# One hybrid layer: pooling and gated linear recurrence mixer, then squared-ReLU MLP

A Trainium2 kernel in Tile, and a series of changes to it. Each change is traced through the code, then its result is given.

The kernel keeps the activations that enter dense products transposed in SBUF and forms every dense product on TensorE as three matmuls over a high and a low part of each operand, made by `split` or `split_xt` on ScalarE and VectorE. `load_w` streams each dense weight block through a ring of slots, in the first phase two for `raw` and four each for `whi` and `wlo`. The first phase builds V for heads 0 and 1 and q, f and k for head 0, then runs six recurrence heads by a pairwise-level scheme while the generator `beside` feeds the next head's projections to TensorE. The second phase applies the output projection, the squared-ReLU MLP in eight groups and the final norm. Tile derives all semaphores from the accesses, and PSUM results pass through the tags `dense`, `score` and `misc`, whose slots are taken in code order.

## The reference

~~~python
import math
import jax, jax.numpy as jnp
from jax import lax
import numpy as np
D_MODEL = 1024
BATCH = 1
SEQ = 1024
DEPTH = 1
D_MIX = D_MODEL
POOL_WINDOWS = (2, 4, 8, 16)
POOL_GROUPS = len(POOL_WINDOWS)
POOL_CH = 64
POOL_WIDTH = POOL_GROUPS * POOL_CH
MAX_WIN = max(POOL_WINDOWS)
HGRN_WIDTH = D_MIX - POOL_WIDTH
HGRN_HEAD_DIM = 128
HGRN_HEADS = HGRN_WIDTH // HGRN_HEAD_DIM
CHUNK = 64
D_FF = 4 * D_MODEL
RMS_EPS = 1e-5
IN_WIDTH = POOL_WIDTH + 4 * HGRN_WIDTH
kernel_name = "hymba_pool_hgrn2_hybrid"
def rms_norm(x, g, eps=RMS_EPS):
    xf = x.astype(jnp.float32)
    y = xf * lax.rsqrt(jnp.mean(xf * xf, axis=-1, keepdims=True) + eps)
    return (y * g.astype(jnp.float32)).astype(x.dtype)
def pool_mixer(u, w, scale):
    B, S, _ = u.shape
    uf = u.astype(jnp.float32)
    c = jnp.cumsum(uf, axis=1)
    cp = jnp.pad(c, ((0, 0), (MAX_WIN, 0), (0, 0)))
    t = jnp.arange(S)
    groups = []
    for gi, win in enumerate(POOL_WINDOWS):
        lo, hi = gi * POOL_CH, (gi + 1) * POOL_CH
        win_sum = c[:, :, lo:hi] - cp[:, MAX_WIN - win:MAX_WIN - win + S, lo:hi]
        cnt = jnp.minimum(t + 1, win).astype(jnp.float32)[None, :, None]
        groups.append(win_sum / cnt - uf[:, :, lo:hi])
    p = jnp.stack(groups, axis=2)
    y = jnp.einsum('bsgc,gcd->bsgd', p, w.astype(jnp.float32)).reshape(B, S, POOL_WIDTH)
    return (y * scale.astype(jnp.float32)).astype(u.dtype)
def _to_chunks(t, B, S):
    return t.reshape(B, S // CHUNK, CHUNK, HGRN_HEADS, HGRN_HEAD_DIM).transpose(1, 0, 3, 2, 4)
def hgrn2_mixer(q_raw, f_raw, i_raw, g_raw, lb, norm_g):
    B, S, _ = q_raw.shape
    z = f_raw.astype(jnp.float32)
    lbf = lb.astype(jnp.float32)
    log_f = jnp.logaddexp(jnp.log(lbf), jnp.log1p(-lbf) + jax.nn.log_sigmoid(z))
    k = (1.0 - lbf) * jax.nn.sigmoid(-z)
    q = jax.nn.silu(q_raw.astype(jnp.float32))
    v = i_raw.astype(jnp.float32)
    qc, kc, vc, fc = (_to_chunks(a, B, S) for a in (q, k, v, log_f))
    causal = jnp.tril(jnp.ones((CHUNK, CHUNK), dtype=bool))[None, None, :, :, None]
    def chunk_step(state, inp):
        qb, kb, vb, lfb = inp
        b = jnp.cumsum(lfb, axis=2)
        diff = jnp.where(causal, b[:, :, :, None, :] - b[:, :, None, :, :], -jnp.inf)
        scores = jnp.einsum('bhtk,bhsk,bhtsk->bhts', qb, kb, jnp.exp(diff))
        o = (jnp.einsum('bhts,bhsv->bhtv', scores, vb)
             + jnp.einsum('bhtk,bhkv->bhtv', qb * jnp.exp(b), state))
        b_last = b[:, :, -1:, :]
        new_state = (jnp.exp(b_last[:, :, 0, :])[..., None] * state
                     + jnp.einsum('bhsk,bhsv->bhkv', kb * jnp.exp(b_last - b), vb))
        return new_state, o
    s0 = jnp.zeros((B, HGRN_HEADS, HGRN_HEAD_DIM, HGRN_HEAD_DIM), jnp.float32)
    _, o = lax.scan(chunk_step, s0, (qc, kc, vc, fc))
    o = o.transpose(1, 0, 3, 2, 4).reshape(B, S, HGRN_HEADS, HGRN_HEAD_DIM)
    o = o * lax.rsqrt(jnp.mean(o * o, axis=-1, keepdims=True) + RMS_EPS)
    o = o.reshape(B, S, HGRN_WIDTH) * norm_g.astype(jnp.float32)
    o = o * jax.nn.silu(g_raw.astype(jnp.float32))
    return o.astype(q_raw.dtype)
def setup_inputs(seed: int = 0) -> dict:
    key = jax.random.key(seed)
    ks = jax.random.split(key, 12)
    f32 = jnp.float32
    x = jax.random.normal(ks[0], (BATCH, SEQ, D_MODEL), f32)
    norm_mix_g = 1.0 + 0.05 * jax.random.normal(ks[1], (DEPTH, D_MODEL), f32)
    w_in = jax.random.normal(ks[2], (DEPTH, D_MODEL, IN_WIDTH), f32) * D_MODEL ** -0.5
    pool_w = jax.random.normal(ks[3], (DEPTH, POOL_GROUPS, POOL_CH, POOL_CH), f32) * POOL_CH ** -0.5
    pool_scale = 1.0 + 0.1 * jax.random.normal(ks[4], (DEPTH, POOL_WIDTH), f32)
    hgrn_lb_logits = 0.5 * jax.random.normal(ks[5], (DEPTH, HGRN_WIDTH), f32)
    hgrn_norm_g = 1.0 + 0.05 * jax.random.normal(ks[6], (DEPTH, HGRN_WIDTH), f32)
    w_out = jax.random.normal(ks[7], (DEPTH, D_MIX, D_MODEL), f32) * D_MIX ** -0.5
    norm_mlp_g = 1.0 + 0.05 * jax.random.normal(ks[8], (DEPTH, D_MODEL), f32)
    w_up = jax.random.normal(ks[9], (DEPTH, D_MODEL, D_FF), f32) * D_MODEL ** -0.5
    w_down = jax.random.normal(ks[10], (DEPTH, D_FF, D_MODEL), f32) * D_FF ** -0.5
    final_norm_g = 1.0 + 0.05 * jax.random.normal(ks[11], (D_MODEL,), f32)
    return {"x": x, "norm_mix_g": norm_mix_g, "w_in": w_in, "pool_w": pool_w,
            "pool_scale": pool_scale, "hgrn_lb_logits": hgrn_lb_logits,
            "hgrn_norm_g": hgrn_norm_g, "w_out": w_out, "norm_mlp_g": norm_mlp_g,
            "w_up": w_up, "w_down": w_down, "final_norm_g": final_norm_g}
def reference(x, norm_mix_g, w_in, pool_w, pool_scale, hgrn_lb_logits, hgrn_norm_g,
              w_out, norm_mlp_g, w_up, w_down, final_norm_g):
    lb_cum = jnp.cumsum(jax.nn.softmax(hgrn_lb_logits.astype(jnp.float32), axis=0), axis=0)
    lower_bounds = lb_cum - lb_cum[0:1]
    splits = [POOL_WIDTH + j * HGRN_WIDTH for j in range(4)]
    for l in range(DEPTH):
        h = rms_norm(x, norm_mix_g[l])
        u = h @ w_in[l]
        u_pool, q_raw, f_raw, i_raw, g_raw = jnp.split(u, splits, axis=-1)
        y_pool = pool_mixer(u_pool, pool_w[l], pool_scale[l])
        y_hgrn = hgrn2_mixer(q_raw, f_raw, i_raw, g_raw, lower_bounds[l], hgrn_norm_g[l])
        x = x + jnp.concatenate([y_pool, y_hgrn], axis=-1) @ w_out[l]
        h2 = rms_norm(x, norm_mlp_g[l])
        x = x + jnp.square(jax.nn.relu(h2 @ w_up[l])) @ w_down[l]
    return rms_norm(x, final_norm_g)
_drawn_inputs = setup_inputs
def setup_inputs(seed=0):
    import zlib
    import numpy as np
    out = dict(_drawn_inputs(seed))
    spreads = {}
    factors = {}
    for name, (base, spread) in spreads.items():
        noise = np.random.default_rng([zlib.crc32(name.encode()), seed]).standard_normal(out[name].shape)
        drawn = base * np.exp(spread * noise) if base else spread * noise
        out[name] = __import__('jax').numpy.asarray(drawn.astype(out[name].dtype))
    for name, factor in factors.items():
        out[name] = (out[name] * factor).astype(out[name].dtype)
    return out
~~~

## The kernel

This version passes the check below.

~~~python
from contextlib import ExitStack
import numpy as np
import concourse.bass as bass
import concourse.tile as tile
from concourse import mybir
from concourse.masks import make_identity
from concourse._compat import with_exitstack
F32 = mybir.dt.float32
F32R = mybir.dt.float32r
BF16 = mybir.dt.bfloat16
U8 = mybir.dt.uint8
AF = mybir.ActivationFunctionType
ALU = mybir.AluOpType
P = 128
S = 1024
D = 1024
NT = S // P
KT = D // P
POOL_W = 256
HW = 768
NH = 6
D_FF = 4096
EPS = 1e-5
WINDOWS = (2, 4, 8, 16)
PAD = 16
MIXED_AT = 3
LAGS = {"start": 9, "near": (3, 0), "level": 4, "64": 2, "keys": 3, "updates": 2, "output": 4}
WARM_UP = 14
MIX_ORDER = (2, 3, 4, 5, 6, 0, 1, 7)
LEVELS = (1, 2, 4, 8, 16, 32)
FF_GROUP = 4
N_GROUPS = D_FF // (P * FF_GROUP)
def storage_tile(chunk):
    return chunk // 2 + chunk % 2 * (NT // 2)
def storage_rows():
    order = np.empty((NT, P), np.int64)
    for c in range(NT):
        chunk = np.arange(c * P, (c + 1) * P)
        order[storage_tile(c)] = chunk[::-1] if c % 2 else chunk
    return order.reshape(S)
@with_exitstack
def kernel_body(
    ctx: ExitStack,
    tc: tile.TileContext,
    x: bass.AP,
    x_t: bass.AP,
    norm_mix_g: bass.AP,
    w_in: bass.AP,
    pool_w: bass.AP,
    pool_scale: bass.AP,
    hgrn_lb_logits: bass.AP,
    hgrn_norm_g: bass.AP,
    w_out: bass.AP,
    norm_mlp_g: bass.AP,
    w_up: bass.AP,
    w_down: bass.AP,
    final_norm_g: bass.AP,
    masks_in: bass.AP,
    pool_const: bass.AP,
    out: bass.AP,
):
    nc = tc.nc
    pe, act, dve, pool = nc.tensor, nc.scalar, nc.vector, nc.gpsimd
    const = ctx.enter_context(tc.tile_pool(name="const", bufs=1))
    big = ctx.enter_context(tc.tile_pool(name="big", bufs=4))
    psd = ctx.enter_context(tc.tile_pool(name="psd", bufs=3, space=bass.MemoryType.PSUM))
    pss = ctx.enter_context(tc.tile_pool(name="pss", bufs=2, space=bass.MemoryType.PSUM))
    psm = ctx.enter_context(tc.tile_pool(name="psm", bufs=3, space=bass.MemoryType.PSUM))
    def dense_ps(name):
        return psd.tile([P, 512], F32, tag="dense", name=name)
    def score_ps(name):
        return pss.tile([P, 512], F32, tag="score", name=name)
    def misc_ps(name):
        return psm.tile([P, 512], F32, tag="misc", name=name)
    ident = const.tile([P, P], F32, name="ident")
    make_identity(nc, ident)
    dmask = const.tile([P, 32], U8, name="dmask")
    lmask = const.tile([P, len(LEVELS) * 2, NT // 2, 32], U8, name="lmask")
    ones = const.tile([P, 32], F32, name="ones")
    pconst = const.tile([P, 2, PAD + 1], F32, name="pconst")
    nhalf = const.tile([P, NT], F32, name="nhalf")
    pool.memset(nhalf, -0.5)
    junk = const.tile([P, 512], BF16, name="junk")
    g1 = const.tile([P, KT], F32, name="g1")
    pscale = const.tile([P, 2], F32, name="pscale")
    hg = const.tile([P, NH], F32, name="hg")
    lbl = const.tile([P, NH], F32, name="lbl")
    lb = const.tile([P, NH], F32, name="lb")
    om = const.tile([P, NH], F32, name="om")
    pw = const.tile([P, 2, P], F32, name="pw")
    def bcast_row(row, name):
        t = const.tile([P, D], F32, tag="gb", name=name)
        nc.sync.dma_start(t, row.partition_broadcast(P))
        return t
    def split(hi, lo, src):
        act.copy(hi, src)
        dve.tensor_tensor(out=lo, in0=src, in1=hi.bitcast(F32), op=ALU.subtract)
    def mm3(ps, lhs, rhs, start, stop):
        (lh, ll), (rh, rl) = lhs, rhs
        pe.matmul(ps, lh, rh, start=start, stop=False)
        pe.matmul(ps, lh, rl, start=False, stop=False)
        pe.matmul(ps, ll, rh, start=False, stop=stop)
    def rstd_of(ss, n, width, small, name):
        ms = small.tile([P, n], F32, tag="ms", name=f"ms_{name}")
        dve.tensor_scalar(ms, ss, 1.0 / width, EPS, op0=ALU.mult, op1=ALU.add)
        r = small.tile([P, n], F32, tag="rstd", name=f"rstd_{name}")
        pool.tensor_tensor(out=r, in0=ms, in1=nhalf[:, :n], op=ALU.pow)
        return r
    def transposed(src, hi, lo, col, name):
        for b in range(2):
            pt = misc_ps(f"pt_{name}_{b}")
            for j in range(4):
                pe.transpose(pt[:, j * P:(j + 1) * P], src[:, (4 * b + j) * P:(4 * b + j + 1) * P], ident)
            pv = pt.rearrange("p (j t) -> p j t", j=4)
            split(hi[:, 4 * b:4 * b + 4, col:col + P], lo[:, 4 * b:4 * b + 4, col:col + P], pv)
    def big_pair(name):
        return [
            tuple(big.tile([P, KT, 512], F32R, tag="big", name=f"{name}_{part}{h}") for part in ("hi", "lo"))
            for h in range(2)
        ]
    small = ctx.enter_context(tc.tile_pool(name="small", bufs=4))
    wring = {"raw": [], "split": [], "n": 0}
    wring["raw"] += [ctx.enter_context(tc.tile_pool(name="wraw", bufs=2))] * 2
    wring["split"] += [ctx.enter_context(tc.tile_pool(name="wsplit", bufs=4))] * 4
    def load_w(src, shape, name, queue=nc.sync):
        n = wring["n"]
        wring["n"] += 1
        raw = wring["raw"][n % len(wring["raw"])].tile([P, *shape], F32, tag="raw", name=f"raw_{name}")
        queue.dma_start(raw, src)
        pool_ = wring["split"][n % len(wring["split"])]
        hi = pool_.tile([P, *shape], F32R, tag="whi", name=f"whi_{name}")
        lo = pool_.tile([P, *shape], F32R, tag="wlo", name=f"wlo_{name}")
        split(hi, lo, raw)
        return hi, lo
    w_in_v = w_in[0].rearrange("(j p) c -> p j c", p=P)
    w_up_v = w_up[0].rearrange("(j p) c -> p j c", p=P)
    mixp = tc.alloc_tile_pool(name="mixp", bufs=NH, side="right")
    mix = [None] * KT
    with ExitStack() as pa:
        ha = pa.enter_context(tc.tile_pool(name="ha", bufs=2))
        HALF = S // 2
        V0 = POOL_W + 2 * HW
        def strided(t, offset, dims):
            ap = t[:, :] if len(t.shape) == 2 else t.rearrange("p a b -> p (a b)")
            return bass.AP(ap.tensor, ap.offset + offset, [ap.ap[0], *[list(d) for d in dims]])
        def queries(t, m):
            return strided(t, m, [(HALF - m, 2), (2 * m, HALF // (2 * m)), (1, m)])
        def keys(t, m):
            return strided(t, 0, [(HALF + m, 2), (2 * m, HALF // (2 * m)), (1, m)])
        def sibling(t, of_keys, m):
            n = HALF // m
            off, step = (1, n - 1) if of_keys else (0, n + 1)
            return strided(t, off, [(step, 2), (2, n // 2), (0, m)])
        def v_weights(pair):
            c0 = V0 + pair * 256
            return [load_w(w_in_v[:, 4 * b:4 * b + 4, c0:c0 + 256], [4, 256], f"v{pair}_{b}") for b in range(2)]
        warm = small.tile([P, 1], F32, tag="ss", name="warm")
        act.activation(warm, nhalf[:, :1], AF.Square)
        act.dma_start(g1, norm_mix_g)
        dve.memset(junk, 0.0)
        for i in range(WARM_UP):
            pe.matmul(score_ps(f"warm_{i}"), junk[:, :P], junk, start=True, stop=True)
        x_t_v = x_t.rearrange("(j p) t -> p j t", p=P)
        def load_xt(h, b, tag, bufs=2):
            t = ha.tile([P, 2, HALF], F32, tag=tag, name=f"xt_{h}_{b}", bufs=bufs)
            nc.sync.dma_start(t, x_t_v[:, 2 * b:2 * b + 2, h * HALF:(h + 1) * HALF])
            return t
        def load_rows(i):
            t = ha.tile([P, D], F32, tag=("T", "Kn")[i % 2], name=f"xn_{i}", bufs=1)
            nc.sync.dma_start(t, x[0, i * P:(i + 1) * P, :])
            return t
        scores = ha.tile([P, NT, P], F32, name="scores", tag="scores", bufs=1)
        hT = big_pair("hT")
        vts = {}
        pool.memset(pw, 0.0)
        pool.memset(scores, 0.0)
        rms_col = const.tile([P, NT], F32, name="rms_col")
        rms_row = const.tile([P, S], F32, tag="gb", name="rms_row")
        def split_xt(t, h, b):
            for e in range(2):
                j = 2 * b + e
                hi, lo = hT[h][0][:, j, :], hT[h][1][:, j, :]
                act.activation(hi, t[:, e, :], AF.Copy, scale=g1[:, j:j + 1])
                dve.scalar_tensor_tensor(
                    out=lo, in0=t[:, e, :], scalar=g1[:, j:j + 1], in1=hi.bitcast(F32), op0=ALU.mult, op1=ALU.subtract
                )
        def row_scales(h, tiles):
            ss = small.tile([P, 4], F32, tag="sso", name=f"ssx_{h}")
            for i, t in enumerate(tiles):
                squares = ha.tile([P, D], BF16, tag="pair", name=f"squares_{h}_{i}", bufs=3)
                act.activation(squares, t, AF.Square, accum_out=ss[:, i:i + 1])
            ms = small.tile([P, 4], F32, tag="ms", name=f"msx_{h}")
            dve.tensor_scalar(ms, ss, 1.0 / D, EPS, op0=ALU.mult, op1=ALU.add)
            r = rms_col[:, 4 * h:4 * h + 4]
            pool.tensor_tensor(out=r, in0=ms, in1=nhalf[:, :4], op=ALU.pow)
            rb = ha.tile([P, 4, P], F32, tag="pair", name=f"rb_{h}", bufs=3)
            dve.tensor_copy(rb, r[:, :, None].to_broadcast([P, 4, P]))
            pt = misc_ps(f"pt_rms_{h}")
            for i in range(4):
                pe.transpose(pt[:, i * P:(i + 1) * P], rb[:, i, :], ident)
            act.copy(rms_row[:, h * HALF:(h + 1) * HALF], pt)
        def finish(work):
            while True:
                try:
                    next(work)
                except StopIteration as end:
                    return end.value
        def dense_V(pair, ws, i):
            if i == 0:
                for hd in (2 * pair, 2 * pair + 1):
                    vts[hd] = ha.tile([P, NT, P], F32, tag="V", name=f"V_{hd}", bufs=3)
            ps = dense_ps(f"ps_v{pair}_{i}")
            for e in range(2):
                h, c = hT[(i + e) // 4], ((i + e) % 4) * P
                for j in range(KT):
                    w = ws[j // 4]
                    mm3(
                        ps[:, e * 256:(e + 1) * 256],
                        (h[0][:, j, c:c + P], h[1][:, j, c:c + P]),
                        (w[0][:, j % 4, :], w[1][:, j % 4, :]),
                        j == 0, j == KT - 1,
                    )
                    if j % 2:
                        yield
            return ps
        def scaled_V(pair, ps, i):
            for hd in range(2):
                for e in range(2):
                    act.activation(
                        vts[2 * pair + hd][:, i + e, :], ps[:, e * 256 + hd * P:e * 256 + (hd + 1) * P],
                        AF.Copy, scale=rms_col[:, i + e:i + e + 1],
                    )
        def col_tile(c0, name):
            return load_w(w_in_v[:, :, c0:c0 + P], [KT, P], name)
        def dense_T(dst, w, h, name):
            ps = dense_ps(f"ps_{name}_{h}")
            for j in range(KT):
                mm3(ps, (w[0][:, j, :], w[1][:, j, :]), (hT[h][0][:, j, :], hT[h][1][:, j, :]), j == 0, j == KT - 1)
                yield
            rv, pv = rms_row[:, h * HALF:(h + 1) * HALF], ps
            if len(dst.shape) == 3:
                rv, pv = rv.rearrange("p (c t) -> p c t", t=P), pv.rearrange("p (c t) -> p c t", t=P)
            dve.tensor_tensor(out=dst, in0=pv, in1=rv, op=ALU.mult)
            return ps
        def gated(t, w, h, name):
            sl = t[:, h * HALF:(h + 1) * HALF]
            ps = yield from dense_T(sl, w, h, name)
            act.activation(ps, sl, AF.Sigmoid)
            dve.tensor_tensor(out=sl, in0=ps, in1=sl, op=ALU.mult)
        def forget(f, k, w, h, hd):
            f, k = (t[:, h * HALF:(h + 1) * HALF] for t in (f, k))
            yield from dense_T(k, w, h, f"f{hd}")
            act.activation(f, k, AF.Sigmoid)
            act.activation(k, k, AF.Sigmoid, scale=-1.0)
            dve.tensor_scalar(k, k, om[:, hd:hd + 1], None, op0=ALU.mult)
            pool.tensor_scalar(f, f, om[:, hd:hd + 1], lb[:, hd:hd + 1], op0=ALU.mult, op1=ALU.add)
        def head_tiles(hd):
            return [ha.tile([P, S], F32, tag=tag, name=f"{tag}_{hd}") for tag in "QFK"]
        def gate_input(hd):
            return ha.tile([P, S], F32, tag="G", name=f"g_{hd}", bufs=1)
        def q_weights(hd):
            return col_tile(POOL_W + hd * P, f"q_{hd}")
        def f_weights(hd):
            return col_tile(POOL_W + HW + hd * P, f"f{hd}")
        xts, xns, w0 = {}, [], []
        for b, tag in enumerate("QQKK"):
            xts[0, b] = load_xt(0, b, tag)
            split_xt(xts[0, b], 0, b)
            if b < 2:
                c0 = V0
                w0.append(load_w(w_in_v[:, 4 * b:4 * b + 4, c0:c0 + 256], [4, 256], f"v0_{b}"))
        xns = [load_rows(i) for i in range(4)]
        wq = q_weights(0)
        for b, tag in enumerate("FFGS"):
            xts[1, b] = load_xt(1, b, tag, 2 if tag == "F" else 1)
            if b == 1:
                wf = f_weights(0)
            split_xt(xts[1, b], 1, b)
        xns += [load_rows(i) for i in range(4, NT)]
        pool.memset(ones, 1.0)
        mraw = ha.tile([P, len(LEVELS) * 2 + 1, 32], mybir.dt.int32, tag="Kn", name="mraw", bufs=1)
        nc.sync.dma_start(mraw, masks_in)
        nc.sync.dma_start(pconst, pool_const)
        nc.sync.dma_start(pscale, pool_scale)
        nc.sync.dma_start(hg, hgrn_norm_g)
        nc.sync.dma_start(lbl, hgrn_lb_logits)
        for k in range(2):
            for e in range(2):
                nc.sync.dma_start(pw[e * 64:(e + 1) * 64, k, e * 64:(e + 1) * 64], pool_w[0, 2 * k + e])
        for li in range(0, 2 * len(LEVELS), 2):
            act.copy(lmask[:, li:li + 2], mraw[:, li:li + 2, None, :].to_broadcast([P, 2, NT // 2, 32]))
        act.copy(dmask, mraw[:, 2 * len(LEVELS), :])
        mx = small.tile([P, NH], F32, tag="lbt", name="lb_shift")
        dve.tensor_tensor(out=mx, in0=lbl, in1=lbl, op=ALU.subtract)
        ex = small.tile([P, NH], F32, tag="lbt", name="lb_exp")
        act.activation(ex, mx, AF.Exp)
        rc = small.tile([P, NH], F32, tag="lbt", name="lb_rcp")
        dve.reciprocal(rc, ex)
        sm = small.tile([P, NH], F32, tag="lbt", name="lb_soft")
        dve.tensor_tensor(out=sm, in0=ex, in1=rc, op=ALU.mult)
        dve.tensor_tensor(out=lb, in0=sm, in1=sm, op=ALU.subtract)
        dve.tensor_scalar(om, lb, -1.0, 1.0, op0=ALU.mult, op1=ALU.add)
        q, f, k = head_tiles(0)
        for h in range(2):
            vps = [finish(dense_V(0, w0, i)) for i in (4 * h, 4 * h + 2)]
            row_scales(h, xns[4 * h:4 * h + 4])
            for e, ps in enumerate(vps):
                scaled_V(0, ps, 4 * h + 2 * e)
            finish(gated(q, wq, h, "q_0"))
            finish(forget(f, k, wf, h, 0))
        def column_sums(ps, terms, cols):
            for g in range(4):
                pe.matmul(ps[g * 32:(g + 1) * 32, cols], ones, terms[:, :, g, :], start=True, stop=True)
        def hgrn(hd, q, f, k, vt):
            sc = scores
            d0 = ha.tile([P, S], F32, tag="pair", name=f"d0_{hd}", bufs=3)
            dve.tensor_tensor(out=d0, in0=q, in1=k, op=ALU.mult)
            dve.tensor_tensor(out=q, in0=q, in1=f, op=ALU.mult)
            d1 = ha.tile([P, HALF], F32, tag="pair", name=f"d1_{hd}", bufs=3)
            dve.tensor_tensor(
                out=d1.rearrange("p (a n m) -> p a n m", a=2, m=1), in0=queries(q, 1), in1=keys(k, 1), op=ALU.mult
            )
            dec = ha.tile([P, S], F32, tag="T", name=f"dec_{hd}", bufs=1)
            t_m, off = deepen(q, k, f, dec, 0, 1)
            ps = score_ps(f"sc_{hd}_near")
            yield LAGS["near"][0]
            column_sums(ps, d0.rearrange("p (c g x) -> p c g x", g=4, x=32), slice(0, 256))
            yield LAGS["near"][1]
            column_sums(ps, d1.rearrange("p (c g x) -> p c g x", g=4, x=16), slice(256, 384))
            for g in range(4):
                pr = slice(g * 32, (g + 1) * 32)
                dve.copy_predicated(
                    sc[pr, :, pr], dmask[pr, None, :].to_broadcast([32, NT, 32]),
                    ps[pr, :256].rearrange("p (c x) -> p c x", x=32),
                )
                dve.copy_predicated(
                    strided(sc[pr], 1 + g * 32, [(HALF - 1, 2), (P, NT // 2), (2, 16)]),
                    lmask[pr, 0:2, :, g % 2 * 16:g % 2 * 16 + 16],
                    ps[pr, 256:384].rearrange("p (a c x) -> p a c x", a=2, x=16),
                )
            for li, m in enumerate(LEVELS[1:], 1):
                if m > 2:
                    t_m, off = deepen(q, k, t_m, dec, off, m // 2)
                kq = ha.tile([P, 2, HALF], F32, tag="pair", name=f"kq_{hd}_{m}", bufs=3)
                ks, qs = kq[:, 0, :], kq[:, 1, :].rearrange("p (a j x) -> p a j x", a=2, x=P // 2)
                act.copy(strided(ks, 0, [(m, 2), (2 * m, HALF // (2 * m)), (1, m)]), keys(k, m))
                act.copy(qs.rearrange("p a j (n m) -> p a (j n) m", m=m), queries(q, m))
                yield LAGS["level"]
                ps = score_ps(f"sc_{hd}_{m}")
                for c in range(NT // 2):
                    for g in range(2):
                        pe.matmul(
                            strided(ps[g * 64:(g + 1) * 64], c * 32, [(128, 2), (1, 32)]),
                            ks[:, c * P + g * 64:c * P + (g + 1) * 64], qs[:, :, c, g * 32:(g + 1) * 32],
                            start=True, stop=True,
                        )
                for g in range(2):
                    pr = slice(g * 64, (g + 1) * 64)
                    for a in range(2):
                        dve.copy_predicated(
                            strided(sc[pr], g * 64 + (a * HALF or m), [(P, NT // 2), (2 * m, 32 // m), (1, m)]),
                            lmask[pr, 2 * li + a, :, :].rearrange("p j (n m) -> p j n m", m=m),
                            ps[pr, a * P:(a + 1) * P].rearrange("p (j n m) -> p j n m", j=NT // 2, m=m),
                        )
            t_m, off = deepen(q, k, t_m, dec, off, 32)
            yield LAGS["64"]
            ps = score_ps(f"sc_{hd}_64")
            for i in (0, 4, 1, 5, 2, 6, 3, 7):
                a = i // 4 * 64
                pe.matmul(
                    ps[a:a + 64, i * 64:(i + 1) * 64], k[:, i * P + a:i * P + a + 64],
                    q[:, i * P + 64 - a:i * P + P - a], start=True, stop=True,
                )
            act.copy(sc[:64, :4, 64:], ps[:64, :256].rearrange("p (c t) -> p c t", c=4))
            act.copy(sc[64:, 4:, :64], ps[64:, 256:].rearrange("p (c t) -> p c t", c=4))
            t_m, off = deepen(q, k, t_m, dec, off, 64)
            kn = ha.tile([P, NT, P], F32, tag="Kn", name=f"kn_{hd}", bufs=1)
            st = ha.tile([P, NT, P], F32, tag="S", name=f"st_{hd}", bufs=1)
            yield LAGS["keys"]
            for b in range(2):
                pt = misc_ps(f"ptk_{hd}_{b}")
                for c in range(4 - b):
                    t0 = (4 * b + c) * P
                    pe.transpose(pt[:, c * P:(c + 1) * P], k[:, t0:t0 + P], ident)
                act.copy(kn[:, 4 * b:4 * b + 4 - b, :], pt[:, :(4 - b) * P].rearrange("p (c t) -> p c t", c=4 - b))
            yield LAGS["updates"]
            pus = []
            for b in range(2):
                pu = misc_ps(f"pu_{hd}_{b}")
                for c in range(4 - b):
                    i = 4 * b + c
                    pe.matmul(pu[:, c * P:(c + 1) * P], kn[:, i, :], vt[:, i, :], start=True, stop=True)
                pus.append(pu)
            for c in range(NT - 1):
                i, nxt = storage_tile(c), storage_tile(c + 1)
                u = pus[i // 4][:, (i % 4) * P:(i % 4 + 1) * P]
                if c == 0:
                    dve.tensor_copy(st[:, nxt, :], u)
                else:
                    dve.scalar_tensor_tensor(
                        out=st[:, nxt, :], in0=st[:, i, :], scalar=t_m[:, i:i + 1], in1=u, op0=ALU.mult, op1=ALU.add,
                    )
            yield LAGS["output"]
            on = ha.tile([P, NT, P], F32, tag="Kn", name=f"on_{hd}", bufs=1)
            for b in range(2):
                po = misc_ps(f"po_{hd}_{b}")
                for c in range(4):
                    i = 4 * b + c
                    pe.matmul(po[:, c * P:(c + 1) * P], sc[:, i, :], vt[:, i, :], start=True, stop=i == 0)
                    if i:
                        pe.matmul(po[:, c * P:(c + 1) * P], q[:, i * P:(i + 1) * P], st[:, i, :], start=False, stop=True)
                ss = small.tile([P, 4], F32, tag="sso", name=f"sso_{hd}_{b}")
                for c in range(4):
                    act.activation(junk[:, :P], po[:, c * P:(c + 1) * P], AF.Square, accum_out=ss[:, c:c + 1])
                r = rstd_of(ss, 4, P, small, f"o_{hd}_{b}")
                dve.tensor_tensor(
                    out=on[:, 4 * b:4 * b + 4, :], in0=po.rearrange("p (c t) -> p c t", c=4),
                    in1=r[:, :, None].to_broadcast([P, 4, P]), op=ALU.mult,
                )
            return on
        def deepen(q, k, t_m, dec, off, m):
            n = S // (2 * m)
            dve.tensor_tensor(out=queries(q, m), in0=queries(q, m), in1=sibling(t_m, False, m), op=ALU.mult)
            dve.tensor_tensor(out=keys(k, m), in0=keys(k, m), in1=sibling(t_m, True, m), op=ALU.mult)
            tv = t_m.rearrange("p (n two) -> p n two", two=2)
            nxt = dec[:, off:off + n]
            dve.tensor_tensor(out=nxt, in0=tv[:, :, 0], in1=tv[:, :, 1], op=ALU.mult)
            return nxt, off + n
        def mixed(hd, on, gate):
            t = mixp.tile([P, S], F32, tag="mix", name=f"mix_{2 + hd}")
            for b in range(2):
                pt = misc_ps(f"pto_{hd}_{b}")
                for c in range(4):
                    pe.transpose(pt[:, c * P:(c + 1) * P], on[:, 4 * b + c, :], ident)
                sl = slice(b * 512, (b + 1) * 512)
                dve.scalar_tensor_tensor(
                    out=t[:, sl], in0=pt, scalar=hg[:, hd:hd + 1], in1=gate[:, sl], op0=ALU.mult, op1=ALU.mult
                )
            mix[2 + hd] = t
        def by_chunk(ap, h):
            v = ap.rearrange("p (c two t) -> p c two t", two=2, t=P)[:, :, h, :]
            return v[:, :, ::-1] if h else v
        def pool_input(kt):
            u = ha.tile([P, S], F32, tag="GQ"[kt], name=f"u_{kt}", bufs=1 + kt)
            w = col_tile(kt * P, f"pool{kt}")
            for h in range(2):
                yield from dense_T(by_chunk(u, h), w, h, f"pool{kt}")
            wins = [ha.tile([P, S], F32, tag=tag, name=f"win{tag}_{kt}") for tag in "KF"]
            prev = u
            for lev in range(2 * kt + 2):
                sh = 1 << lev
                w = wins[lev % 2]
                dve.tensor_copy(w[:, :sh], prev[:, :sh])
                dve.tensor_tensor(out=w[:, sh:], in0=prev[:, sh:], in1=prev[:, :S - sh], op=ALU.add)
                prev = w
            for e in range(2):
                pr = slice(e * 64, (e + 1) * 64)
                w = wins[e]
                dve.tensor_tensor(out=w[pr, :PAD], in0=w[pr, :PAD], in1=pconst[pr, kt, :PAD], op=ALU.mult)
                dve.scalar_tensor_tensor(
                    out=u[pr, :], in0=w[pr, :], scalar=pconst[pr, kt, PAD:], in1=u[pr, :],
                    op0=ALU.mult, op1=ALU.subtract,
                )
            return u
        def pool_output(kt, u):
            t = ha.tile([P, S], F32, tag="V", name=f"mix_{kt}", bufs=3)
            for b in range(2):
                ps = misc_ps(f"psp_{kt}_{b}")
                pe.matmul(ps, pw[:, kt, :], u[:, b * 512:(b + 1) * 512], start=True, stop=True)
                for h in range(2):
                    c0 = h * 512 + b * 256
                    dve.tensor_scalar(
                        t[:, c0:c0 + 256].rearrange("p (c t) -> p c t", t=P), by_chunk(ps, h),
                        pscale[:, kt:kt + 1], None, op0=ALU.mult,
                    )
            mix[kt] = t
        def beside(hd):
            if hd + 1 < NH:
                heads[hd + 1] = q, f, k = head_tiles(hd + 1)
                wq = q_weights(hd + 1)
                for h in range(2):
                    yield from gated(q, wq, h, f"q_{hd + 1}")
                wf = f_weights(hd + 1)
                for h in range(2):
                    yield from forget(f, k, wf, h, hd + 1)
                if hd % 2 == 1:
                    pair = (hd + 1) // 2
                    vw = v_weights(pair)
                    for i in range(0, NT, 2):
                        ps = yield from dense_V(pair, vw, i)
                        scaled_V(pair, ps, i)
            else:
                u0 = yield from pool_input(0)
                u1 = yield from pool_input(1)
            gates[hd] = g = gate_input(hd)
            wg = col_tile(POOL_W + 3 * HW + hd * P, f"g_{hd}")
            for h in range(2):
                yield from gated(g, wg, h, f"g_{hd}")
                if hd + 1 == NH:
                    pool_output(h, (u0, u1)[h])
        heads, gates = {0: (q, f, k)}, {}
        with tc.manual_schedule(engines={mybir.EngineType.PE}):
            chain = hgrn(0, *heads[0], vts[0])
            lag = next(chain) + LAGS["start"]
            for hd in range(NH):
                work = beside(hd)
                step = 0
                while lag is not None:
                    for _ in range(lag):
                        next(work, None)
                    if step == MIXED_AT and hd:
                        mixed(hd - 1, on, gates[hd - 1])
                    step += 1
                    try:
                        lag = next(chain)
                    except StopIteration as end:
                        on, lag = end.value, None
                if hd + 1 < NH:
                    chain = hgrn(hd + 1, *heads[hd + 1], vts[hd + 1])
                    lag = next(chain)
                finish(work)
            mixed(NH - 1, on, gates[NH - 1])
        def row_block(src, r0, n, c0, name):
            return load_w(src[r0 * P:(r0 + n) * P, c0:c0 + 512].rearrange("(j p) c -> p j c", p=P), [n, 512], name)
        def out_weights(dh):
            blocks = [None] * (KT // 2)
            for j in MIX_ORDER[:-1:2]:
                blocks[j // 2] = row_block(w_out[0], j // 2 * 2, 2, dh * 512, f"wo_{dh}_{j // 2}")
            return blocks
        ws = out_weights(0)
        mT = big_pair("mT")
        for h in range(2):
            for j in MIX_ORDER:
                split(mT[h][0][:, j, :], mT[h][1][:, j, :], mix[j][:, h * 512:(h + 1) * 512])
    mixp.release()
    with ExitStack() as pb:
        xb = pb.enter_context(tc.tile_pool(name="xb", bufs=8, reuse_waits="tile"))
        wring["raw"].append(pb.enter_context(tc.tile_pool(name="wraw_b", bufs=1, reuse_waits="tile")))
        wring["split"] += [pb.enter_context(tc.tile_pool(name="wsplit_b", bufs=2, reuse_waits="tile"))] * 2
        hb = pb.enter_context(tc.tile_pool(name="hb", bufs=1, side="right", reuse_waits="tile"))
        xs = []
        for i in range(NT):
            t = xb.tile([P, D], F32, tag="x", name=f"x_{i}")
            nc.sync.dma_start(t, x[0, i * P:(i + 1) * P, :])
            xs.append(t)
        g2 = bcast_row(norm_mlp_g, "g2")
        sss = [small.tile([P, 2], F32, tag="ss2", name=f"ss2_{i}", bufs=8) for i in range(NT)]
        def rstd_of_parts(parts, name):
            for n, ss in enumerate(parts):
                t = small.tile([P, 1], F32, tag="part", name=f"ms{n}_{name}", bufs=8)
                if n == 0:
                    dve.tensor_scalar(t, ss, 1.0 / D, EPS, op0=ALU.mult, op1=ALU.add)
                else:
                    dve.scalar_tensor_tensor(out=t, in0=ss, scalar=1.0 / D, in1=ms, op0=ALU.mult, op1=ALU.add)
                ms = t
            r = small.tile([P, 1], F32, tag="rstd", name=f"rstd_{name}")
            pool.tensor_tensor(out=r, in0=ms, in1=nhalf[:, :1], op=ALU.pow)
            return r
        hns = []
        def mlp_input(i):
            transposed(hns[i], *h2T[i // 4], (i % 4) * P, f"h2_{i}")
        h2T = None
        for dh in range(2):
            if dh:
                ws = out_weights(dh)
            cs = slice(dh * 512, (dh + 1) * 512)
            pso = {}
            for i in range(NT):
                ahead = [i] if i > 1 else [0, 1] if i == 0 else []
                for e in ahead:
                    pso[e] = dense_ps(f"ps_o_{dh}_{e}")
                for n, j in enumerate(MIX_ORDER):
                    w = ws[j // 2]
                    for e in ahead:
                        m, c = mT[e // 4], (e % 4) * P
                        mm3(pso[e], (m[0][:, j, c:c + P], m[1][:, j, c:c + P]), (w[0][:, j % 2, :], w[1][:, j % 2, :]), n == 0, n == KT - 1)
                ps = pso[i]
                dve.tensor_tensor(out=xs[i][:, cs], in0=ps, in1=xs[i][:, cs], op=ALU.add)
                act.activation(junk, xs[i][:, cs], AF.Square, accum_out=sss[i][:, dh:dh + 1])
                if dh:
                    r = rstd_of_parts([sss[i][:, e:e + 1] for e in range(2)], f"n2_{i}")
                    hn = hb.tile([P, D], F32, tag="hid", name=f"hn_{i}", bufs=8)
                    dve.scalar_tensor_tensor(out=hn, in0=xs[i], scalar=r, in1=g2, op0=ALU.mult, op1=ALU.mult)
                    hns.append(hn)
                    if i == 4:
                        h2T = big_pair("h2T")
                    for n in {4: (0, 1), 5: (2,), 6: (3,)}.get(i, ()):
                        mlp_input(n)
        gf = bcast_row(final_norm_g[None, :], "gf")
        for g in range(N_GROUPS):
            hid = [
                tuple(hb.tile([P, S], F32R, tag="hid", name=f"hid{part}_{g}_{a}", bufs=8) for part in "hl")
                for a in range(FF_GROUP)
            ]
            wus = [load_w(w_up_v[:, :, (g * FF_GROUP + a) * P:(g * FF_GROUP + a + 1) * P], [KT, P], f"wu_{g}_{a}") for a in range(FF_GROUP)]
            order = [(a, h) for h in range(2) for a in range(FF_GROUP)] if g == 0 else [(a, h) for a in range(FF_GROUP) for h in range(2)]
            for a, h in order:
                ps = dense_ps(f"ps_u_{g}_{a}_{h}")
                w = wus[a]
                for j in range(KT):
                    mm3(ps, (w[0][:, j, :], w[1][:, j, :]), (h2T[h][0][:, j, :], h2T[h][1][:, j, :]), j == 0, j == KT - 1)
                r = hb.tile([P, 512], F32, tag="relu", name=f"relu_{g}_{a}_{h}", bufs=2)
                act.activation(r, ps, AF.Relu)
                sl = slice(h * 512, (h + 1) * 512)
                sq = hb.tile([P, 512], F32, tag="sq", name=f"sq_{g}_{a}_{h}", bufs=2)
                dve.tensor_tensor(out=sq, in0=ps, in1=r, op=ALU.mult)
                split(hid[a][0][:, sl], hid[a][1][:, sl], sq)
                if g == h == 0:
                    for n in ((4,), (5, 6), (7,), ())[a]:
                        mlp_input(n)
            wds = [
                [row_block(w_down[0], g * FF_GROUP + 2 * b, 2, dh * 512, f"wd_{g}_{dh}_{b}") for b in range(2)]
                for dh in range(2)
            ]
            last = g == N_GROUPS - 1
            pieces = [(i, c0, 512) for c0 in (0, 512) for i in range(NT)]
            if last:
                pieces = [(i, c0, n) for i in range(NT) for c0, n in ([(0, 512), (512, 512)] if i + 1 < NT else [(0, 512), (512, 256), (768, 256)])]
            for i, c0, n in pieces:
                cs = slice(c0, c0 + n)
                ps = dense_ps(f"ps_d_{g}_{c0}_{i}")[:, :n]
                c = slice(i * P, (i + 1) * P)
                for a in range(FF_GROUP):
                    w = wds[c0 // 512][a // 2]
                    wc = slice(c0 % 512, c0 % 512 + n)
                    mm3(ps, (hid[a][0][:, c], hid[a][1][:, c]), (w[0][:, a % 2, wc], w[1][:, a % 2, wc]), a == 0, a == FF_GROUP - 1)
                dve.tensor_tensor(out=xs[i][:, cs], in0=ps, in1=xs[i][:, cs], op=ALU.add)
                if not last:
                    continue
                if c0 == 0:
                    sss[i] = []
                    y = [hb.tile([P, 512], F32, tag=tag, name=f"y{tag}_{i}", bufs=2) for tag in ("relu", "sq")]
                ss = small.tile([P, 1], F32, tag="ss3", name=f"ss3_{i}_{c0}")
                act.activation(junk[:, :n], xs[i][:, cs], AF.Square, accum_out=ss)
                sss[i].append(ss)
                dve.tensor_tensor(out=y[c0 // 512][:, wc], in0=xs[i][:, cs], in1=gf[:, cs], op=ALU.mult)
                if c0 + n == D:
                    r = rstd_of_parts(sss[i], f"n3_{i}")
                    dve.tensor_scalar(y[0], y[0], r, None, op0=ALU.mult)
                    act.mul(y[1], y[1], r)
                    for oh in range(2):
                        (nc.sync, act)[oh].dma_start(out[0, i * P:(i + 1) * P, oh * 512:(oh + 1) * 512], y[oh])
_INS = [
    "x", "x_t", "norm_mix_g", "w_in", "pool_w", "pool_scale", "hgrn_lb_logits", "hgrn_norm_g",
    "w_out", "norm_mlp_g", "w_up", "w_down", "final_norm_g",
]
_BY_COLUMN = ["norm_mix_g", "pool_scale", "hgrn_lb_logits", "hgrn_norm_g"]
_OUTS = [((1, S, D), "float32")]
def _constants():
    s, col = np.arange(P)[:, None], np.arange(32)[None, :]
    masks = np.zeros((P, 2 * len(LEVELS) + 1, 32), np.int32)
    for li, m in enumerate(LEVELS):
        for odd in range(2):
            masks[:, 2 * li + odd, :] = s // m == 2 * ((s // 64 * 32 + col) // m) + odd
    masks[:, -1, :] = s % 32 == col
    pc = np.zeros((P, 2, PAD + 1), np.float32)
    for kt in range(2):
        for e in range(2):
            win = WINDOWS[2 * kt + e]
            pc[e * 64:(e + 1) * 64, kt, :PAD] = win / np.minimum(np.arange(PAD) + 1, win)
            pc[e * 64:(e + 1) * 64, kt, PAD] = 1.0 / win
    return {"masks": masks, "pool_const": pc}
def kernel(**inputs):
    import concourse.bacc as _bacc
    import concourse.tile as _tile
    from concourse import mybir as _mybir
    from concourse.bass_utils import run_bass_kernel_spmd as _run
    nc = _bacc.Bacc("TRN2", target_bir_lowering=False, num_devices=1)
    arrays, args = {}, []
    order = storage_rows()
    given = {n: np.ascontiguousarray(inputs[n]) for n in _INS if n != "x_t"}
    given["x"] = np.ascontiguousarray(given["x"][:, order])
    given["x_t"] = np.ascontiguousarray(given["x"][0].T)
    for n in _BY_COLUMN:
        given[n] = np.ascontiguousarray(given[n].reshape(-1, P).T)
    given = {n: given[n] for n in _INS}
    for name, a in {**given, **_constants()}.items():
        arrays[f"in_{name}_dram"] = a
        args.append(nc.dram_tensor(f"in_{name}_dram", a.shape, _mybir.dt.from_np(a.dtype), kind="ExternalInput").ap())
    for i, (shape, dtype) in enumerate(_OUTS):
        dt = _mybir.dt.from_np(np.dtype(dtype))
        args.append(nc.dram_tensor(f"out_{i}_dram", shape, dt, kind="ExternalOutput").ap())
    with _tile.TileContext(nc) as tc:
        kernel_body(tc, *args)
    r = _run(nc, [arrays], core_ids=[0])
    return np.ascontiguousarray(r.results[0]["out_0_dram"][:, np.argsort(order)])
~~~

## The check

Each version is built for the chip and then run in the instruction-level simulator with its race detector on. The run must end, and the outputs must be finite and agree with the reference within bounds. A version can fail by a data race (a PSUM bank conflict among them), a semaphore race, a deadlock, NaN or inf, wrong values, a read of memory that it has not written, or a refusal by the build. The simulator fills memory that was never written with NaN and refuses most reads of bytes that still belong to an earlier tile. Tile gives a tile its slot at its first write; tiles of one tag take their slots in the order in which the code first writes them, while other ready work may be reordered; a deadlock over slots is found when the kernel is built.

## Change 1, to the kernel above

~~~diff
--- before.py
+++ after.py
@@ -25,7 +25,7 @@
 PAD = 16
 MIXED_AT = 3
 LAGS = {"start": 9, "near": (3, 0), "level": 4, "64": 2, "keys": 3, "updates": 2, "output": 4}
-WARM_UP = 14
+WARM_UP = 10
 MIX_ORDER = (2, 3, 4, 5, 6, 0, 1, 7)
 LEVELS = (1, 2, 4, 8, 16, 32)
 FF_GROUP = 4
@@ -163,7 +163,9 @@
         x_t_v = x_t.rearrange("(j p) t -> p j t", p=P)
         def load_xt(h, b, tag, bufs=2):
             t = ha.tile([P, 2, HALF], F32, tag=tag, name=f"xt_{h}_{b}", bufs=bufs)
-            nc.sync.dma_start(t, x_t_v[:, 2 * b:2 * b + 2, h * HALF:(h + 1) * HALF])
+            for e in range(2 if h == b == 0 else 1):
+                js = slice(e, e + 1) if h == b == 0 else slice(0, 2)
+                nc.sync.dma_start(t[:, js], x_t_v[:, 2 * b + js.start:2 * b + js.stop, h * HALF:(h + 1) * HALF])
             return t
         def load_rows(i):
             t = ha.tile([P, D], F32, tag=("T", "Kn")[i % 2], name=f"xn_{i}", bufs=1)
@@ -213,11 +215,12 @@
             for e in range(2):
                 h, c = hT[(i + e) // 4], ((i + e) % 4) * P
                 for j in range(KT):
-                    w = ws[j // 4]
+                    per = KT // len(ws)
+                    w = ws[j // per]
                     mm3(
                         ps[:, e * 256:(e + 1) * 256],
                         (h[0][:, j, c:c + P], h[1][:, j, c:c + P]),
-                        (w[0][:, j % 4, :], w[1][:, j % 4, :]),
+                        (w[0][:, j % per, :], w[1][:, j % per, :]),
                         j == 0, j == KT - 1,
                     )
                     if j % 2:
@@ -264,11 +267,9 @@
             return col_tile(POOL_W + HW + hd * P, f"f{hd}")
         xts, xns, w0 = {}, [], []
         for b, tag in enumerate("QQKK"):
+            w0.append(load_w(w_in_v[:, 2 * b:2 * b + 2, V0:V0 + 256], [2, 256], f"v0_{b}"))
             xts[0, b] = load_xt(0, b, tag)
             split_xt(xts[0, b], 0, b)
-            if b < 2:
-                c0 = V0
-                w0.append(load_w(w_in_v[:, 4 * b:4 * b + 4, c0:c0 + 256], [4, 256], f"v0_{b}"))
         xns = [load_rows(i) for i in range(4)]
         wq = q_weights(0)
         for b, tag in enumerate("FFGS"):
~~~

The change loads the first V weights as four two-row-block tiles ahead of each `load_xt`, splits the first activation load in two, and lowers `WARM_UP` to 10. Two things are to be checked: whether `j // per` and `j % per` in `dense_V` pick the right block for every `j`, and whether `wq` and `wf` can get `whi` and `wlo` slots before the matmuls that need them.

Block `b` of `w0` holds rows `2 * b` and `2 * b + 1` of `w_in_v`. With `len(ws)` = 4, `per` is 2, so `j // per` and `j % per` name exactly those rows for `j` = 0 to 7. `v_weights` returns two blocks of four rows, and there `per` is 4. The indexing is right.

In the first phase all entries of `wring["split"]` are the one pool `wsplit` with `bufs=4`, so `whi` and `wlo` have four slots each. The code writes `v0_0`, `v0_1`, `v0_2`, `v0_3` first, which fills both tags, and then `q_0` and `f0`. Every `v0` tile is last read by `dense_V(0, w0, 6)`, in the pass `h` = 1.

That product writes `ps_v0_6`, tag `dense`. The first writes of this tag run `ps_v0_0`, `ps_v0_2`, `ps_q_0_0`, `ps_f0_0`, `ps_v0_4`, `ps_v0_6`. `ps_q_0_0` is first written by a matmul that reads `whi_q_0`. So `whi_q_0` waits for a `v0` slot, that slot waits for `ps_v0_6`, and `ps_v0_6` waits behind `ps_q_0_0`. The circle is closed and the build deadlocks.

Verdict: it deadlocks.

Result: the version deadlocked.

~~~text
DeadlockException: Deadlock detected!
Tile whi_q_0_196 (needed by I-198, InstTensorCopy from kernel.py::96) is waiting for a slot of tag 'whi' of pool 'wsplit' (bufs=4); all of that tag's slots are held by whi_v0_0_139, whi_v0_1_152, whi_v0_2_164, whi_v0_3_176.
Tile raw_q_1_654 (needed by I-655, InstDMACopy from kernel.py::129) is waiting for a slot of tag 'raw' of pool 'wraw' (bufs=2); all of that tag's slots are held by raw_f0_208, raw_q_0_194.
Tile g2_3667 (needed by I-3668, InstDMACopy from kernel.py::93) is waiting for a slot of tag 'gb' of pool 'const' (bufs=1); all of that tag's slots are held by rms_row_136.
If the tiles on a line above must be live at the same time, raise bufs= for their tag or give some of them another tag.
  line 684, in kernel: with _tile.TileContext(nc) as tc:
~~~

## Change 2, to the kernel above

~~~diff
--- before.py
+++ after.py
@@ -25,7 +25,7 @@
 PAD = 16
 MIXED_AT = 3
 LAGS = {"start": 9, "near": (3, 0), "level": 4, "64": 2, "keys": 3, "updates": 2, "output": 4}
-WARM_UP = 14
+WARM_UP = 8
 MIX_ORDER = (2, 3, 4, 5, 6, 0, 1, 7)
 LEVELS = (1, 2, 4, 8, 16, 32)
 FF_GROUP = 4
@@ -163,7 +163,9 @@
         x_t_v = x_t.rearrange("(j p) t -> p j t", p=P)
         def load_xt(h, b, tag, bufs=2):
             t = ha.tile([P, 2, HALF], F32, tag=tag, name=f"xt_{h}_{b}", bufs=bufs)
-            nc.sync.dma_start(t, x_t_v[:, 2 * b:2 * b + 2, h * HALF:(h + 1) * HALF])
+            for e in range(2 if h == b == 0 else 1):
+                js = slice(e, e + 1) if h == b == 0 else slice(0, 2)
+                nc.sync.dma_start(t[:, js], x_t_v[:, 2 * b + js.start:2 * b + js.stop, h * HALF:(h + 1) * HALF])
             return t
         def load_rows(i):
             t = ha.tile([P, D], F32, tag=("T", "Kn")[i % 2], name=f"xn_{i}", bufs=1)
@@ -213,11 +215,12 @@
             for e in range(2):
                 h, c = hT[(i + e) // 4], ((i + e) % 4) * P
                 for j in range(KT):
-                    w = ws[j // 4]
+                    per = KT // len(ws)
+                    w = ws[j // per]
                     mm3(
                         ps[:, e * 256:(e + 1) * 256],
                         (h[0][:, j, c:c + P], h[1][:, j, c:c + P]),
-                        (w[0][:, j % 4, :], w[1][:, j % 4, :]),
+                        (w[0][:, j % per, :], w[1][:, j % per, :]),
                         j == 0, j == KT - 1,
                     )
                     if j % 2:
@@ -264,11 +267,9 @@
             return col_tile(POOL_W + HW + hd * P, f"f{hd}")
         xts, xns, w0 = {}, [], []
         for b, tag in enumerate("QQKK"):
+            w0.append(load_w(w_in_v[:, 2 * b:2 * b + 2, V0:V0 + 256], [2, 256], f"v0_{b}"))
             xts[0, b] = load_xt(0, b, tag)
             split_xt(xts[0, b], 0, b)
-            if b < 2:
-                c0 = V0
-                w0.append(load_w(w_in_v[:, 4 * b:4 * b + 4, c0:c0 + 256], [4, 256], f"v0_{b}"))
         xns = [load_rows(i) for i in range(4)]
         wq = q_weights(0)
         for b, tag in enumerate("FFGS"):
~~~

The change issues the first V weights as four `[2, 256]` loads interleaved with the activation loads, halves the first activation load, and sets `WARM_UP` to 8. Two things are to be checked: whether the `whi` and `wlo` slots suffice for four `w0` pairs with `wq` and `wf` in program order, and whether `per` maps each `j` to its rows of `w_in`.

`wring["split"]` lists pool `wsplit` four times, so tags `whi` and `wlo` have `bufs=4` slots each in the first phase. The loop over `"QQKK"` writes the pairs `v0_0` to `v0_3`, which takes four of four. `q_weights(0)` asks for a fifth pair and `f_weights(0)` for a sixth.

A `v0` slot comes free after its last read, in `dense_V(0, w0, 6)` of the pass `h` = 1. In program order `finish(gated(q, wq, h, "q_0"))` of the pass `h` = 0 stands before it. Moving the later product ahead is not possible: both write tiles of tag `dense`, whose first writes keep code order, and `ps_q_0_0` comes before `ps_v0_4` and `ps_v0_6`. The first matmul into `ps_q_0_0` reads `whi_q_0`. Hence `whi_q_0` needs a `v0` slot, the slot needs `ps_v0_6`, `ps_v0_6` needs `ps_q_0_0`, and `ps_q_0_0` needs `whi_q_0`.

`per` is 8 // 4 = 2 for `w0` and 4 for `v_weights`, so every `j` would find its row. The slots alone stop the build in a deadlock.

Verdict: it deadlocks.

Result: the version deadlocked.

~~~text
DeadlockException: Deadlock detected!
Tile whi_q_0_192 (needed by I-194, InstTensorCopy from kernel.py::96) is waiting for a slot of tag 'whi' of pool 'wsplit' (bufs=4); all of that tag's slots are held by whi_v0_0_135, whi_v0_1_148, whi_v0_2_160, whi_v0_3_172.
Tile raw_q_1_650 (needed by I-651, InstDMACopy from kernel.py::129) is waiting for a slot of tag 'raw' of pool 'wraw' (bufs=2); all of that tag's slots are held by raw_f0_204, raw_q_0_190.
Tile g2_3663 (needed by I-3664, InstDMACopy from kernel.py::93) is waiting for a slot of tag 'gb' of pool 'const' (bufs=1); all of that tag's slots are held by rms_row_132.
If the tiles on a line above must be live at the same time, raise bufs= for their tag or give some of them another tag.
  line 684, in kernel: with _tile.TileContext(nc) as tc:
~~~

## Change 3, to the kernel above

~~~diff
--- before.py
+++ after.py
@@ -25,7 +25,7 @@
 PAD = 16
 MIXED_AT = 3
 LAGS = {"start": 9, "near": (3, 0), "level": 4, "64": 2, "keys": 3, "updates": 2, "output": 4}
-WARM_UP = 14
+WARM_UP = 8
 MIX_ORDER = (2, 3, 4, 5, 6, 0, 1, 7)
 LEVELS = (1, 2, 4, 8, 16, 32)
 FF_GROUP = 4
@@ -122,14 +122,17 @@
     wring = {"raw": [], "split": [], "n": 0}
     wring["raw"] += [ctx.enter_context(tc.tile_pool(name="wraw", bufs=2))] * 2
     wring["split"] += [ctx.enter_context(tc.tile_pool(name="wsplit", bufs=4))] * 4
-    def load_w(src, shape, name, queue=nc.sync):
+    def w_tiles(shape, name):
         n = wring["n"]
         wring["n"] += 1
         raw = wring["raw"][n % len(wring["raw"])].tile([P, *shape], F32, tag="raw", name=f"raw_{name}")
-        queue.dma_start(raw, src)
         pool_ = wring["split"][n % len(wring["split"])]
         hi = pool_.tile([P, *shape], F32R, tag="whi", name=f"whi_{name}")
         lo = pool_.tile([P, *shape], F32R, tag="wlo", name=f"wlo_{name}")
+        return raw, hi, lo
+    def load_w(src, shape, name):
+        raw, hi, lo = w_tiles(shape, name)
+        nc.sync.dma_start(raw, src)
         split(hi, lo, raw)
         return hi, lo
     w_in_v = w_in[0].rearrange("(j p) c -> p j c", p=P)
@@ -163,7 +166,9 @@
         x_t_v = x_t.rearrange("(j p) t -> p j t", p=P)
         def load_xt(h, b, tag, bufs=2):
             t = ha.tile([P, 2, HALF], F32, tag=tag, name=f"xt_{h}_{b}", bufs=bufs)
-            nc.sync.dma_start(t, x_t_v[:, 2 * b:2 * b + 2, h * HALF:(h + 1) * HALF])
+            for e in range(2 if h == b == 0 else 1):
+                js = slice(e, e + 1) if h == b == 0 else slice(0, 2)
+                nc.sync.dma_start(t[:, js], x_t_v[:, 2 * b + js.start:2 * b + js.stop, h * HALF:(h + 1) * HALF])
             return t
         def load_rows(i):
             t = ha.tile([P, D], F32, tag=("T", "Kn")[i % 2], name=f"xn_{i}", bufs=1)
~~~

The change moves tile creation from `load_w` into `w_tiles`, removes the `queue` parameter, loads the first activation tile by two DMAs, and lowers `WARM_UP` to 8. Two things are to be checked: whether `load_w` still fills `raw` before `split` for every caller, and whether the two DMAs in `load_xt` write all of `t` from the matching rows of `x_t_v`.

The new `load_w` calls `w_tiles(shape, name)`, then `nc.sync.dma_start(raw, src)`, then `split(hi, lo, raw)`. The DMA writes the whole of `raw` and stands before both reads in `split`, so Tile makes them wait for it. The `"QQKK"` loop, `v_weights`, `col_tile`, `row_block` and the `w_up` list pass exactly a source, a shape and a name. None passes `queue`, and its default was `nc.sync`, so each transfer stays on the same queue. The order of pool picks through `wring["n"]` is unchanged, with two `w0` pairs, `q_0` and `f0` in the four `whi` and `wlo` slots.

In `load_xt`, `h == b == 0` gives `js` = `0:1` and `1:2`, reading rows 0 and 1 of `x_t_v`. Every other call has one pass with `js` = `0:2` and rows `2 * b` to `2 * b + 1`. Both planes that `split_xt` reads are written.

`WARM_UP` only counts matmuls on `junk` into `score` tiles that no line reads. The Trainium skill's page "TensorE: Matmul & The Clock Gate" ties such activity to the array clock. Values are untouched because nothing reads those tiles.

Verdict: it passes the check.

Result: the version passed the check.

## Change 4, to the kernel above

~~~diff
--- before.py
+++ after.py
@@ -25,7 +25,7 @@
 PAD = 16
 MIXED_AT = 3
 LAGS = {"start": 9, "near": (3, 0), "level": 4, "64": 2, "keys": 3, "updates": 2, "output": 4}
-WARM_UP = 14
+WARM_UP = 8
 MIX_ORDER = (2, 3, 4, 5, 6, 0, 1, 7)
 LEVELS = (1, 2, 4, 8, 16, 32)
 FF_GROUP = 4
@@ -163,7 +163,9 @@
         x_t_v = x_t.rearrange("(j p) t -> p j t", p=P)
         def load_xt(h, b, tag, bufs=2):
             t = ha.tile([P, 2, HALF], F32, tag=tag, name=f"xt_{h}_{b}", bufs=bufs)
-            nc.sync.dma_start(t, x_t_v[:, 2 * b:2 * b + 2, h * HALF:(h + 1) * HALF])
+            for e in range(2 if h == b == 0 else 1):
+                js = slice(e, e + 1) if h == b == 0 else slice(0, 2)
+                nc.sync.dma_start(t[:, js], x_t_v[:, 2 * b + js.start:2 * b + js.stop, h * HALF:(h + 1) * HALF])
             return t
         def load_rows(i):
             t = ha.tile([P, D], F32, tag=("T", "Kn")[i % 2], name=f"xn_{i}", bufs=1)
@@ -213,11 +215,12 @@
             for e in range(2):
                 h, c = hT[(i + e) // 4], ((i + e) % 4) * P
                 for j in range(KT):
-                    w = ws[j // 4]
+                    per = KT // len(ws)
+                    w = ws[j // per]
                     mm3(
                         ps[:, e * 256:(e + 1) * 256],
                         (h[0][:, j, c:c + P], h[1][:, j, c:c + P]),
-                        (w[0][:, j % 4, :], w[1][:, j % 4, :]),
+                        (w[0][:, j % per, :], w[1][:, j % per, :]),
                         j == 0, j == KT - 1,
                     )
                     if j % 2:
~~~

The change lowers `WARM_UP` to 8, loads the first activation tile by two DMAs, and derives the weight block index in `dense_V` from `len(ws)`. Two things are to be checked: whether `per` selects the right block and row for each weight list that `dense_V` receives, and whether the slices `js` in `load_xt` cover `t` with the right rows of `x_t_v`.

`dense_V` receives `w0` for pair 0 and the list from `v_weights` for pairs 1 and 2. Both hold two pairs of tiles of shape `[4, 256]`, cut from `w_in_v[:, 4 * b:4 * b + 4, ...]`. So `per` = 8 // 2 = 4 each time, `j // per` is 0 for rows 0–3 and 1 for rows 4–7, and `j % per` is the row inside the tile. The first pairs `v0_0`, `v0_1`, `q_0`, `f0` fill four of four `whi` slots, and no fifth pair stands in the code before `dense_V(0, w0, 6)`, the last reader of `w0`.

For the first tile `js` is `0:1` and then `1:2`, loaded from `x_t_v` rows 0 and 1; for the rest it is `0:2` from rows `2 * b` and `2 * b + 1`. The Trainium skill's page "DMA: Bandwidth & Descriptors" says that two DMAs of one queue are not ordered against each other. Here they write disjoint planes of `t`, and `split_xt` reads plane `e` after the DMA that Tile records as its writer.

The eight warm-up matmuls write `score` tiles without a reader.

Verdict: it passes the check.

Result: the version passed the check.
